# A change to a kernel

A Trainium2 kernel in Tile. Each change is traced through the code before it is run; then its result is given, and at the end why.

## The inputs

From the reference program:

~~~python
D_MODEL = 1024
BATCH = 1
SEQ = 256
DEPTH = 2
CTX_LEN = 256
GRID_W = 64
EPS = 1e-6
FOURIER_GROUPS = 4
FOURIER_GD = 64
FOURIER_W = FOURIER_GROUPS * FOURIER_GD
ATT_HEADS = 8
ATT_KV_HEADS = 2
ATT_GROUP = ATT_HEADS // ATT_KV_HEADS
HEAD_DIM = 64
ATT_W = ATT_HEADS * HEAD_DIM
ATT_KV_W = ATT_KV_HEADS * HEAD_DIM
HG_HEADS = 4
HG_DK = 64
HG_DV = 64
HG_W = HG_HEADS * HG_DK
MIX_W = FOURIER_W + ATT_W + HG_W
OFF_FOURIER = 0
OFF_Q = OFF_FOURIER + FOURIER_W
OFF_K = OFF_Q + ATT_W
OFF_V = OFF_K + ATT_KV_W
OFF_FF = OFF_V + ATT_KV_W
OFF_FB = OFF_FF + HG_W
OFF_I = OFF_FB + HG_W
OFF_HQ = OFF_I + HG_W
OFF_G = OFF_HQ + HG_W
PROJ_W = OFF_G + HG_W
D_FF = -(-8 * D_MODEL // (3 * 256)) * 256
ROPE_THETA = 10000.0
Q_BLOCK = 128
HG_CHUNK = 64
N_MIXERS = 2
A_Q_HEADS = 16
A_KV_HEADS = 4
A_HALF_WINDOW = 128
B_GROUPS = ((128, 1), (512, 4), (2048, 16))
B_Q_HEADS = 8
B_KV_HEADS = 2
D_FF_2 = -(-8 * D_MODEL // (3 * 256)) * 256
A_OUT = A_Q_HEADS * HEAD_DIM
RMS_EPS = 1e-6
def setup_inputs(seed=0):
    out = dict(first_inputs(seed))
    for name, value in second_inputs(seed + 1).items():
        if name != "x":
            out[name + "_2"] = value
    return out
def setup_inputs(seed=0):
    import zlib
    import numpy as np
    out = dict(_drawn_inputs(seed))
    spreads = {}
    factors = {'q_norm': 8.0,
     'k_norm': 8.0,
     'hg_norm': 7.557,
     'final_norm': 2.717,
     'norm_mix_2': 4.686,
     'a_sink_2': 64.0,
     'norm_ffn_2': 3.371}
    for name, (base, spread) in spreads.items():
        noise = np.random.default_rng([zlib.crc32(name.encode()), seed]).standard_normal(out[name].shape)
        drawn = base * np.exp(spread * noise) if base else spread * noise
        out[name] = jnp.asarray(drawn.astype(out[name].dtype))
    for name, factor in factors.items():
        out[name] = (out[name] * factor).astype(out[name].dtype)
    return out
~~~

## The kernel

This version passes the check below. Parts that the changes do not touch are left out, as marked.

~~~python
import math
from contextlib import ExitStack
import numpy as np
import concourse.bacc as bacc
import concourse.bass as bass
import concourse.tile as tile
from concourse import mybir
from concourse.bass_utils import run_bass_kernel_spmd
from concourse.masks import make_identity
F32 = mybir.dt.float32
F32R = mybir.dt.float32r
U32 = mybir.dt.uint32
# ... lines 13 to 16 left out
P = 128
D = 1024
KT = D // P
SEQ = 256
D_FF = 2816
PROJ_W = 2304
EPS = 1e-6
FAR = 2.0**60
LEVELS = (1, 2, 4, 8, 16, 32)
A_SLOPES = [2.0 ** (-8.0 * i / 16) for i in range(1, 17)]
B_SLOPES = [2.0 ** (-8.0 * i / 24) for i in range(1, 25)]
def f32(v):
    return float(np.float32(v))
def shape_constants():
# ... lines 31 to 43 left out
    norm = 1.0 / math.sqrt(SEQ * 64)
# ... lines 45 to 55 left out
    dist = np.abs(n[:, None] - n[None])
# ... lines 57 to 59 left out
    dist = np.abs(tok[:, None] - tok[None])
# ... lines 61 to 71 left out
        "k_dist2": f(d_b23),
    }
class Net:
    def __init__(self, ctx, tc, A, out, taps=None, stop=None):
        self.tc, self.nc, self.A, self.out = tc, tc.nc, A, out
        self.taps, self.stop = taps or {}, stop
        self.uid = 0
        self.tail = 2
# ... lines 80 to 85 stand in the diff
        self.cp = pool("const", 1)
        self.wp = pool("weights", 2)
        self.sp = pool("small", 2)
        self.gps = [pool("gates_a", 1), None]
        self.ps = pool("psum", 2, space=PSUM)
    def t(self, pool, shape, dt, tag, bufs=None):
        self.uid += 1
        kw = {} if bufs is None else {"bufs": bufs}
        return pool.tile(list(shape), dt, tag=tag, name=f"{tag}_{self.uid}", **kw)
    def mm_bank(self):
        return self.t(self.ps, [P, 512], F32, "mm", bufs=4)
    def tr_bank(self):
        return self.t(self.ps, [P, 512], F32, "tr", bufs=2)
    def ac_bank(self):
        return self.t(self.ps, [P, 512], F32, "ac", bufs=1)
    def qk_bank(self):
        return self.t(self.ps, [P, 512], F32, "qk", bufs=1)
    def copy(self, out, in_):
        self.flip ^= 1
        if self.flip:
            self.nc.scalar.copy(out, in_)
        else:
# ... lines 108 to 114 stand in the diff
        mm(out, lh, rl, start=False, stop=False)
        mm(out, ll, rh, start=False, stop=stop)
    def tap(self, name, ap):
        if name in self.taps:
            self.nc.sync.dma_start(out=self.taps[name], in_=ap)
    def setup(self):
        nc, A, cp = self.nc, self.A, self.cp
        self.ident = self.t(cp, [P, P], F32, "ident")
        make_identity(nc, self.ident)
        self.ones = self.t(cp, [P, P], F32, "ones")
        nc.vector.memset(self.ones, 1.0)
        self.mhalf = self.t(cp, [P, 16], F32, "mhalf")
        nc.vector.memset(self.mhalf, -0.5)
        self.cs = self.t(cp, [P, 24], F32, "cs")
        self.bcol = self.t(cp, [P, 6, KT], F32, "bcol")
        with self.tc.tile_pool(name="rows", bufs=1) as rp:
            rows = self.t(rp, [64, P], F32, "rows")
# ... lines 132 to 150 left out
    def setup_late(self):
        nc, A = self.nc, self.A
        self.gcol = self.t(self.cp, [P, 32], F32, "gcol")
        with self.tc.tile_pool(name="rows2", bufs=1) as rp:
            rows = self.t(rp, [40, P], F32, "rows2")
# ... lines 156 to 165 left out
    def load(self, pool, name, shape, src, dt=F32):
# ... lines 167 to 174 left out
    def ada_both(self, pool, j, dests, bufs):
        nc, A = self.nc, self.A
        kind = ("sh", "sc", "g")[j % 3]
        ps = [self.qk_bank(), self.ac_bank()]
# ... lines 179 to 196 left out
        for h in range(2):
# ... lines 198 to 200 left out
            if kind == "g":
                bias = self.t(pool, [P, 512], F32, "adabias", bufs=1)
# ... lines 203 to 209 left out
            else:
# ... lines 211 to 219 left out
                for c in range(2):
                    src = out[:, :8].rearrange("p (k c) -> p c k", c=2)[:, c]
                    nc.vector.scalar_tensor_tensor(
                        dests[c][:, 4 * h : 4 * h + 4],
                        src,
                        1.0 if kind == "sc" else 0.0,
                        self.bcol[:, j, 4 * h : 4 * h + 4],
                        op0=ALU.add,
                        op1=ALU.add,
                    )
    def ada_one(self, pool, w, b, j, pairs):
        nc = self.nc
        kind = ("sh", "sc", "g")[j % 3]
        dests = [self.mod_dest(m, j, pool if c == 1 else None) for m, c in pairs]
        accs = [self.t(pool, [P, D], F32, "acc", bufs=2) for _ in pairs]
        brow = self.t(pool, [1, D], F32, "brow", bufs=1)
        nc.sync.dma_start(out=brow, in_=b[j * D : j * D + D].unsqueeze(0))
        for k in range(KT):
            raw = self.t(pool, [P, D], F32, "adaw", bufs=3)
# ... lines 239 to 250 stand in the diff
            if kind == "g":
                for h in range(2):
                    ps = self.ac_bank()
                    s = slice(h * 512, h * 512 + 512)
                    nc.tensor.matmul(ps, self.ones, acc[:, s], start=True, stop=True)
                    nc.scalar.copy(dest[:, s], ps)
            else:
                junk = self.t(pool, [P, P], F32, "colj", bufs=1)
                cols = self.t(pool, [P, KT], F32, "cols", bufs=2)
                for h in range(2):
                    ps = self.ac_bank()
                    for i in range(4):
                        k = 4 * h + i
                        nc.tensor.transpose(
                            ps[:, i * P : i * P + P], acc[:, k * P : k * P + P], self.ident
                        )
                    for i in range(4):
                        k = 4 * h + i
                        nc.scalar.activation(
                            junk, ps[:, i * P : i * P + P], AF.Copy, accum_out=cols[:, k : k + 1]
                        )
                self.col_out(kind, cols, dest)
    def side_jobs(self, jobs=(), rate=0.0):
        self.jobs, self.rate, self.due = list(jobs), rate, 0.0
    def tick(self, all_=False):
        self.due += self.rate
        while self.jobs and (all_ or self.due >= 1.0):
            self.due -= 1.0
            if next(self.jobs[0], "end") == "end":
                self.jobs.pop(0)
    def mod_tiles(self, name, gates=True):
# ... lines 282 to 285 left out
    def mod_dest(self, mods, j, pool=None):
        cols, g, _ = mods
# ... lines 288 to 291 left out
    def fold_gain(self, mods, i, gi):
        self.nc.vector.tensor_mul(
            mods[0][:, 2 * i + 1], mods[0][:, 2 * i + 1], self.gcol[:, gi * 8 : gi * 8 + 8]
        )
    def rstd(self, ss, n, width, tag):
# ... lines 297 to 301 left out
    def row_rstd(self, x, junk):
        nc = self.nc
        ss = self.t(self.sp, [P, 2], F32, "ss")
        for h in range(2):
            hs = slice(h * 512, h * 512 + 512)
# ... lines 307 to 313 left out
    def norm_t(self, pool, res, pair, sh, sc, hT, col0, permute=False):
        nc = self.nc
        hh, hl = hT
        xns = []
        for tt in pair:
            xn = self.t(pool, [P, D], F32, "xn", bufs=2)
            r = self.row_rstd(res[:, tt], xn)
            for h in range(2):
                hs = slice(h * 512, h * 512 + 512)
                nc.vector.tensor_scalar_mul(xn[:, hs], res[:, tt, hs], r)
            xns.append(xn)
        cs = slice(col0, col0 + 256)
        for k in range(0, KT, 2):
            ps = self.tr_bank().rearrange("p (k t) -> p k t", k=2)
            for i in range(2):
                for tt in range(2):
                    nc.tensor.transpose(
                        ps[:, i, tt * P : tt * P + P],
                        xns[tt][:, (k + i) * P : (k + i) * P + P],
                        self.ident,
                    )
            y = self.t(pool, [P, 2, 256], F32, "ynorm", bufs=2)
            for i in range(2):
                src, dst = ps[:, i], y[:, i]
                if permute:
                    src = src.rearrange("p (c b a) -> p c b a", a=4, b=4)
                    dst = dst.rearrange("p (a b c) -> p c b a", a=4, b=4)
                a, b = sc[:, k + i : k + i + 1], sh[:, k + i : k + i + 1]
                if i == 0:
                    nc.vector.tensor_scalar(dst, src, a, b, op0=ALU.mult, op1=ALU.add)
# ... lines 344 to 349 stand in the diff
        for tt in range(4):
            x = self.t(pool, [P, D], F32, "x0", bufs=2)
            nc.sync.dma_start(out=x, in_=srcs[tt // 2][(tt % 2) * P : (tt % 2) * P + P])
            xn = self.t(pool, [P, D], F32, "xn", bufs=2)
            r = self.row_rstd(x, xn)
            nc.vector.tensor_scalar_mul(xn, x, r)
            for k0 in range(0, KT, 4):
                ps = self.tr_bank()
                for k in range(4):
                    nc.tensor.transpose(
                        ps[:, k * P : k * P + P],
                        xn[:, (k0 + k) * P : (k0 + k) * P + P],
                        self.ident,
                    )
                self.copy(xT[:, k0 : k0 + 4, tt], ps.rearrange("p (k t) -> p k t", k=4))
        yield
        hh, hl = hT
        for k in range(KT):
            y = self.t(pool, [P, 4, P], F32, "ynorm", bufs=3)
            for s in range(2):
                a, b = sc[s][:, k : k + 1], sh[s][:, k : k + 1]
                nc.vector.tensor_scalar(
                    y[:, 2 * s : 2 * s + 2], xT[:, k, 2 * s : 2 * s + 2], a, b,
                    op0=ALU.mult, op1=ALU.add,
                )
            self.split(hh[:, k], hl[:, k], y.rearrange("p t q -> p (t q)"))
    def weights(self, w, k0, kn, n0, nw):
        nc = self.nc
        raw = self.t(self.wp, [P, kn, nw], F32, "raw", bufs=3)
        if callable(w):
            for k in range(kn):
                w(raw[:, k], (k0 + k) * P)
        else:
            nc.sync.dma_start(
# ... lines 384 to 394 stand in the diff
        chunks = [(c0, min(2, kn - c0)) for c0 in range(0, kn, 2)]
        ws = {}
        def chunk(ti, c):
            c0, cn = chunks[c]
            if c not in ws:
                ws[c] = self.weights(w, w0 + c0, cn, n0, nw)
            hi, lo = ws[c]
            ts = slice(toks[ti], toks[ti] + P)
            n = nw if widths is None else widths[ti]
            for k in range(cn):
                kk = ktiles[c0 + k]
                self.mm3(
                    acc[ti][:, :n],
                    xh[:, kk, ts],
                    xl[:, kk, ts],
                    hi[:, k, :n],
                    lo[:, k, :n],
# ... lines 412 to 426 stand in the diff
        xh, xl = xT
        acc = [self.mm_bank() for _ in range(nb)]
        ws = {}
        every = slice(0, 512)
        steps = [(c, every) for c in range(KT // 2)]
        if first:
            n = self.nfirst
            steps = [(c, slice(s, s + 256)) for s in (0, 256) for c in range(n)] + steps[n:]
        for c, ts in steps:
            if c not in ws:
                ws[c] = self.weights(w, 2 * c, 2, n0, nb * P)
                self.tick()
            hi, lo = ws[c]
            for f in range(nb):
                fs = slice(f * P, f * P + P)
                for k in range(2):
                    kk = 2 * c + k
                    self.mm3(
                        acc[f][:, ts], hi[:, k, fs], lo[:, k, fs], xh[:, kk, ts], xl[:, kk, ts],
                        start=kk == 0 and ts.start == 0, stop=kk == KT - 1,
                    )
        return acc
    def residual(self, x, gate, ps, n0, nw):
        nc = self.nc
# ... lines 451 to 461 stand in the diff
        nt = len(toks)
        for nf in parts:
            ah = self.t(pool, [P, nf, nt * P], F32R, "acth", bufs=1)
            al = self.t(pool, [P, nf, nt * P], F32R, "actl", bufs=1)
            for c0 in range(0, nf, 4):
                cn = min(4, nf - c0)
                nw = cn * P
                n0 = (f0 + c0) * P
                wide = nt == 4
                if wide:
                    g = self.gemm_t(hT, wg, n0, cn, first=n0 == 0)
                    nw = 512
                else:
                    g = self.gemm(hT, range(KT), wg, 0, n0, nw, toks)
# ... lines 476 to 484 left out
                for i, (a, s) in enumerate(zip(u, sg)):
# ... lines 486 to 490 left out
                    for q in range(cn):
                        nc.tensor.transpose(
                            ps[:, q * P : q * P + P], s[:, q * P : q * P + P], self.ident
                        )
                    ts = slice(i * P, i * P + P)
                    self.split(
                        ah[:, c0 : c0 + cn, ts],
                        al[:, c0 : c0 + cn, ts],
                        ps[:, :nw].rearrange("p (q t) -> p q t", q=cn),
                    )
            while any(g[1][1] is None for g in gates):
                self.tick(all_=True)
            last = f0 + nf == D_FF // P
            if last:
                self.tick(all_=True)
                self.side_jobs()
            ts = [i * P for i in range(nt)]
            step = 2 if last else nt
# ... lines 509 to 516 stand in the diff
        per = 512 // width
        todo = []
        def turn():
            ps_in, hs, ptile, done = todo.pop(0)
            ps = self.tr_bank()
            with self.tc.issue_after(self.last_scores):
                for i in range(4):
                    self.nc.tensor.transpose(
                        ps[:, i * P : i * P + P], ps_in[:, i * P : i * P + P], self.ident
                    )
            src = ps.rearrange("p (h k q) -> p h k q", h=per, k=nkt)
            if (hs.start // per) % self.ev_share == 0:
                self.nc.vector.tensor_copy(ptile[:, hs], src)
            else:
                self.nc.scalar.copy(ptile[:, hs], src)
            if done is not None:
                done()
        for heads, scores, vs, out, before, alt in groups:
            if before is not None:
                before()
            ptile = self.t(pool, [P, 4, nkt, P], F32, "pt", bufs=self.ptbufs)
            def done(ptile=ptile, vs=vs, out=out, alt=alt):
                out(self.pv(ptile, vs, alt))
            for h0 in range(0, 4, per):
                p = self.softmax(pool, scores, heads[h0 : h0 + per], width, sink)
                todo.append((p, slice(h0, h0 + per), ptile, done if h0 + per == 4 else None))
                if len(todo) > self.lag:
                    turn()
        while todo:
            turn()
    def softmax(self, pool, scores, heads, width, sink):
        nc = self.nc
        per = len(heads)
        bank = self.mm_bank()
# ... lines 551 to 558 left out
        if sink is not None:
            nsk = sink[:, heads[0] : heads[0] + per]
# ... lines 561 to 563 left out
        for i in range(per):
            s = slice(i * width, (i + 1) * width)
            nc.scalar.activation(
# ... lines 567 to 569 left out
                scale=-1.0,
# ... lines 571 to 585 left out
        bank = self.qk_bank() if alt else self.ac_bank()
# ... lines 587 to 593 left out
    def heads_out(self, o, mT, kt0, col0, permuted=None):
# ... lines 595 to 606 left out
        nc, A = self.nc, self.A
        self.gain, self.rc, self.rs = {}, {}, {}
# ... lines 609 to 628 left out
        ss = self.t(pool, [P, 8], F32, "hss")[:, :nh]
        nc.vector.reduce_sum(ss, hv(sq), axis=AX.X)
# ... lines 631 to 658 left out
        kv = k.rearrange("p (h d) -> p h d", d=64)
# ... lines 660 to 677 left out
        ps = self.qk_bank()
# ... lines 679 to 683 left out
        ps = self.qk_bank()
# ... lines 685 to 782 left out
        kn = self.t(pool, [P, 2, 2, P], F32, "hkn")
        ps = self.tr_bank()
# ... lines 785 to 842 left out
        ss = self.t(pool, [P, 8], F32, "hss")
        nc.vector.reduce_sum(ss, v(sq), axis=AX.X)
# ... lines 845 to 848 left out
        ps = self.tr_bank()
# ... lines 850 to 859 left out
        nc, A, cp = self.nc, self.A, self.cp
        rows = self.t(pool, [8, P], F32, "lbrows")
# ... lines 862 to 867 left out
        ps = self.tr_bank()
# ... lines 869 to 884 left out
    def mix1(self, hp, pool, l, hT, late=None):
        nc, A = self.nc, self.A
        w = A["w_in"][l]
        ctx_out = l == 0
        allt, xt = [0, 128, 256, 384], [256, 384]
        outt = allt if ctx_out else xt
        seqs = (0, 1) if ctx_out else (1,)
        with self.tc.tile_pool(name=f"rope{l}", bufs=1) as rt:
# ... lines 893 to 898 left out
        es = ExitStack()
# ... lines 900 to 918 left out
        self.tick(all_=True)
# ... lines 920 to 922 left out
        with self.tc.tile_pool(name=f"hg{l}", bufs=2) as hg:
# ... lines 924 to 941 left out
        ksT = self.t(pool, [P, 2, 2, 512], F32R, "ksT", bufs=1)
        acc = self.gemm(hT, range(KT), w, 0, 768, 256, allt)
# ... lines 944 to 947 left out
        qsT = {s: self.t(pool, [P, 8, 256], F32R, "qsT", bufs=len(seqs)) for s in seqs}
        acc = self.gemm(hT, range(KT), w, 0, 256, 512, outt)
# ... lines 950 to 956 left out
        nt, t0 = len(outt), outt[0] // P
        uf = self.t(pool, [P, nt, 256], F32, "uf", bufs=1)
        gs = self.t(pool, [P, nt, 256], F32, "gs", bufs=1)
        acc = self.gemm(hT, range(KT), w, 0, 0, 256, outt)
        for a, tok in zip(acc, outt):
            self.copy(uf[:, tok // P - t0], a[:, :256])
        acc = self.gemm(hT, range(KT), w, 0, 2048, 256, outt)
# ... lines 964 to 968 left out
        mT = self.halves(hp)
# ... lines 970 to 973 left out
        self.ptbufs = 1
        with self.tc.tile_pool(name=f"att{l}", bufs=2) as ap:
# ... lines 976 to 980 left out
            for seq in seqs:
                nk = 512 if seq else 256
                groups = []
# ... lines 984 to 1000 left out
    def halves(self, hp):
        return (
            self.t(hp, [P, KT, 512], F32R, "hh", bufs=1),
            self.t(hp, [P, KT, 512], F32R, "hl", bufs=1),
        )
# ... lines 1006 to 1016 left out
    def diag(self, pool, slopes):
        nc = self.nc
        n = len(slopes)
        dh = self.t(pool, [P, n, P], F32R, "diagh", bufs=3)
        dl = self.t(pool, [P, n, P], F32R, "diagl", bufs=3)
        for i, s in enumerate(slopes):
            nc.scalar.mul(dh[:, i], self.ident, f32(s))
            nc.vector.scalar_tensor_tensor(
                dl[:, i], self.ident, f32(s), dh[:, i].bitcast(F32),
                op0=ALU.mult, op1=ALU.subtract,
            )
        return dh, dl
    def mix_a(self, pool, hT, mT):
        nc, A = self.nc, self.A
        w = A["a_w_in_2"][0]
        toks = [0, 128]
# ... lines 1033 to 1039 stand in the diff
        dist = self.t(pool, [P, 2, 256], F32R, "dist", bufs=1)
        nc.vector.tensor_copy(dist, raw)
        v = self.t(pool, [P, 2, 256], F32, "v", bufs=1)
        ksT = self.t(pool, [P, 2, 4, 256], F32R, "ksT", bufs=1)
        qsT = self.t(pool, [P, 16, 256], F32R, "qsT", bufs=1)
        acc = self.gemm(hT, range(KT), w, 0, 1024, 512, toks)
# ... lines 1046 to 1058 stand in the diff
                def scores(h, dst, kv=kv, qt=qt):
                    mm = nc.tensor.matmul
                    dh, dl = dgs[kv]
                    mm(dst, dh[:, h % 4], dist[:, qt], start=True, stop=False)
                    mm(dst, dl[:, h % 4], dist[:, qt], start=False, stop=False)
                    q = qsT[:, h, qt * P : qt * P + P]
                    for i in range(2):
                        mm(dst, q, ksT[:, i, kv], start=False, stop=i == 1)
                groups.append((
                    range(4 * kv, 4 * kv + 4),
                    scores,
                    [v[:, k, kv * 64 : kv * 64 + 64] for k in range(2)],
                    lambda o, kv=kv, qt=qt: self.heads_out(o, mT, 2 * kv, qt * P),
# ... lines 1072 to 1087 stand in the diff
        nc.vector.tensor_copy(dist[:, 2], raw2)
        v = self.t(pool, [P, 2, 384], F32, "v", bufs=1)
        ksT = self.t(pool, [P, 2, 6, 256], F32R, "ksT", bufs=1)
        qsT = self.t(pool, [P, 24, 256], F32R, "qsT", bufs=1)
        acc = self.gemm(hT, range(KT), w, 0, 1536, 384, toks)
        for i, a in enumerate(acc):
            self.k_store(pool, a[:, :384], 6, ksT[:, :, :, i * P : i * P + P])
# ... lines 1095 to 1100 stand in the diff
            for gs in ((0, 2), (2, 3)):
                n = (gs[1] - gs[0]) * 256
                load = lambda dst, k: nc.sync.dma_start(
                    out=dst.rearrange("p (g c) -> p g c", c=256),
                    in_=wq[kv, k : k + P, gs[0] : gs[1]],
                )
                acc = self.gemm(hT, range(KT), load, 0, 0, n, toks)
                for i, a in enumerate(acc):
# ... lines 1109 to 1115 stand in the diff
            for qt in range(2):
                qs = slice(qt * P, qt * P + P)
                def scores(h, dst, kv=kv, qt=qt, qs=qs):
                    mm = nc.tensor.matmul
                    segs = [
                        (dst[:, :256], dist[:, qt], slice(0, 256)),
                        (dst[:, 256:384], dist[:, 2, :P], qs),
                        (dst[:, 384:], dist[:, 2, P:], qs),
                    ]
                    for g, (o, db, ks) in enumerate(segs):
                        dh, dl = dgs[kv][g]
                        mm(o, dh[:, h % 4], db, start=True, stop=False)
                        mm(o, dl[:, h % 4], db, start=False, stop=False)
                        q = qsT[:, 12 * kv + 4 * g + h % 4, qs]
                        for i in range(2):
                            mm(o, q, ksT[:, i, 2 * g + kv, ks], start=False, stop=i == 1)
                vs = [(k, kv) for k in range(2)] + [(qt, 2 + kv), (qt, 4 + kv)]
                groups.append((
                    range(4 * kv, 4 * kv + 4),
                    scores,
                    [v[:, k, g * 64 : g * 64 + 64] for k, g in vs],
                    lambda o, kv=kv, qt=qt: self.heads_out(o, mT, 2 * kv, qt * P, permuted=qt),
# ... lines 1138 to 1144 stand in the diff
            g = self.t(pool, [P, D], F32, "fing", bufs=1)
            nc.sync.dma_start(out=g, in_=w.partition_broadcast(P))
            for i, tt in enumerate(tts):
                junk = self.t(pool, [P, D], F32, "finj")
                r = self.row_rstd(x[:, tt], junk)
                o = x[:, tt] if dst is None else junk
                nc.vector.scalar_tensor_tensor(o, x[:, tt], r, g, op0=ALU.mult, op1=ALU.mult)
                if dst is not None:
                    nc.sync.dma_start(out=dst[i * P : i * P + P], in_=o)
    def run(self):
        nc, tc, A = self.nc, self.tc, self.A
        tpool = lambda name, bufs=2: tc.tile_pool(name=name, bufs=bufs)
        self.setup()
        es = ExitStack()
        hp = es.enter_context(tpool("hT", 1))
        m0x, m0c = self.mod_tiles("0x"), self.mod_tiles("0c")
        m1x, m1c = self.mod_tiles("1x"), self.mod_tiles("1c")
        b0, b1 = self.mod_tiles("b0"), self.mod_tiles("b1")
# ... lines 1163 to 1168 left out
        hT = self.halves(hp)
# ... lines 1170 to 1179 left out
        with tpool("mix0", 2) as pool:
            self.mask = self.load(pool, "mask", [P, 7, 64], A["k_mask"], U32)
            mT = self.mix1(hp, pool, 0, hT, late=lambda ap: [both(ap, j, 4) for j in (2, 3, 4)])
        self.gps[1] = es.enter_context(tpool("gates_f", 1))
        rp = es.enter_context(tpool("res", 1))
        res = self.t(rp, [P, 2, D], F32, "resx")
        cpool = ExitStack()
        resc = self.t(cpool.enter_context(tpool("resc", 1)), [P, 2, D], F32, "resc")
        reload(resc, res)
        allt, xt = [0, 128, 256, 384], [256, 384]
        rows = [resc[:, 0], resc[:, 1], res[:, 0], res[:, 1]]
        with tpool("ffn0", 1) as pool, tpool("norm", 1) as np_:
            for i, (r, m) in enumerate(((resc, m0c), (res, m0x))):
                s = slice(2 * i, 2 * i + 2)
                self.out_proj(mT, KT, A["w_out"][0], 0, allt[s], rows[s], [m[1][0]] * 2)
                for t in range(2):
                    self.tap(f"mix0_{2 * i + t}", r[:, t])
                self.norm_t(np_, r, (0, 1), m[0][:, 2], m[0][:, 3], mT, 256 * i)
            self.setup_late()
            self.lower_bounds(np_)
            one = lambda *a: self.ada_one(pool, *a)
            jobs = [one(A["w_ada"][0], A["b_ada"][0], 5, [(m0x, 0), (m0c, 1)])]
# ... lines 1202 to 1208 stand in the diff
                if i == 0:
                    hT = self.halves(hp)
                r, m = ((resc, m1c), (res, m1x))[i]
                for t in range(2):
                    self.tap(f"ffn0_{2 * i + t}", r[:, t])
                self.norm_t(np_, r, (0, 1), m[0][:, 0], m[0][:, 1], hT, 256 * i)
            self.ffn(pool, mT, A["w_gate"][0], A["w_up"][0], A["w_down"][0], allt, rows,
                     [m0c] * 2 + [m0x] * 2, (8, 7, 7), after)
        cpool.close()
# ... lines 1218 to 1282 stand in the diff
    arrays = {k: np.asarray(v) for k, v in inputs.items()}
    arrays.update(shape_constants())
    nc = bacc.Bacc("TRN2", target_bir_lowering=False, num_devices=1)
    A = {
        n: nc.dram_tensor(n, a.shape, mybir.dt.from_np(a.dtype), kind="ExternalInput").ap()
        for n, a in arrays.items()
    }
    out = nc.dram_tensor("out_0_dram", (1, SEQ, D), F32, kind="ExternalOutput").ap()
    with tile.TileContext(nc) as tc, ExitStack() as ctx:
        Net(ctx, tc, A, out).run()
    res = run_bass_kernel_spmd(nc, [arrays], core_ids=[0])
    return res.results[0]["out_0_dram"]
~~~

## The check

Each version is built for the chip and then run in the instruction-level simulator with its race detector on. The run must end, and the outputs must be finite and agree with the reference within bounds. A version can fail by a data race, a semaphore race, a deadlock, NaN or inf, wrong values, a read of memory that it has not written, or a refusal by the build. The simulator fills memory that was never written with NaN and refuses most reads of bytes that still belong to an earlier tile. Tile gives a tile its slot at its first write; tiles of one tag take their slots in the order in which the code first writes them, while other ready work may be reordered; a deadlock over slots is found when the kernel is built. The race detector takes semaphore waits and drains, with what follows from them, as order. Queue order serves between TensorE's matmuls and transposes, except in the row-tile case below; on another engine it does not order a compute instruction's write after an earlier compute instruction's read, whatever the distance. It also counts as data races, when nothing orders them, two engines on one PSUM bank and 32-partition quadrant, reads included; two matmuls from different row tiles of one tiling mode into one bank and quadrant; and two Pool instructions in which different Q7 cores both read or both write the same 16 partitions, the cores being counted from each operand's start partition. A wait on an engine's compute instruction covers its earlier compute instructions. Most reads of SBUF or PSUM bytes last written under another tensor's name are refused, padding included.

## Change 1, to the kernel above

~~~diff
--- before.py
+++ after.py
@@ -80,6 +80,9 @@
         self.pbufs = 2
         self.act_share, self.ev_share, self.lag = 2, 2, 3
         self.nfirst = 3
+        self.more, self.odd = None, 0
+        self.pending, self.pend_at = None, 2
+        self.long_tail, self.head = 3, 3
         self.side_jobs()
         self.flip = 0
         pool = lambda name, bufs, **kw: ctx.enter_context(tc.tile_pool(name=name, bufs=bufs, **kw))
@@ -108,7 +111,7 @@
             self.nc.vector.tensor_copy(out, in_)
     def split(self, hi, lo, src):
         self.nc.scalar.copy(hi, src)
-        self.nc.vector.tensor_sub(lo, src, hi.bitcast(F32))
+        return self.nc.vector.tensor_sub(lo, src, hi.bitcast(F32)).ins
     def mm3(self, out, lh, ll, rh, rl, start, stop):
         mm = self.nc.tensor.matmul
         mm(out, lh, rh, start=start, stop=False)
@@ -239,12 +242,14 @@
             nc.sync.dma_start(out=raw, in_=w[k * P : k * P + P, j * D : j * D + D])
             for acc, (_, c) in zip(accs, pairs):
                 s = self.cs[:, c * 8 + k : c * 8 + k + 1]
-                if k == 0:
-                    nc.vector.tensor_scalar_mul(acc, raw, s)
-                else:
-                    nc.vector.scalar_tensor_tensor(
-                        acc, raw, s, acc, op0=ALU.mult, op1=ALU.add
-                    )
+                with self.tc.issue_after(self.anchor):
+                    if k == 0:
+                        nc.vector.tensor_scalar_mul(acc, raw, s)
+                    else:
+                        nc.vector.scalar_tensor_tensor(
+                            acc, raw, s, acc, op0=ALU.mult, op1=ALU.add
+                        )
+                if k > 0:
                     yield
         for acc, dest in zip(accs, dests):
             nc.vector.tensor_add(acc[0:1], acc[0:1], brow)
@@ -344,6 +349,65 @@
                 else:
                     nc.scalar.activation(dst, src, AF.Identity, scale=a, bias=b)
             self.split(hh[:, k : k + 2, cs], hl[:, k : k + 2, cs], y)
+    def norm_row(self, res, tt, sh, sc, hT, permute=False, gain=None):
+        nc, pool = self.nc, self.more
+        hh, hl = hT
+        x = res[:, tt]
+        xn = self.t(pool, [P, D], F32, "xn", bufs=2)
+        halves = [slice(0, 512), slice(512, D)]
+        ss = self.t(self.sp, [P, 4], F32, "ss")
+        for h, hs in enumerate(halves):
+            for i in range(1 if gain is None else 2):
+                if i == 1:
+                    nc.vector.tensor_mul(x[:, hs], x[:, hs], gain[:, hs])
+                nc.scalar.activation(
+                    xn[:, hs], x[:, hs], AF.Square, scale=1 / 32,
+                    accum_out=ss[:, 2 * i + h : 2 * i + h + 1],
+                )
+        r = self.t(self.sp, [P, 2], F32, "rstd")
+        add = dict(op0=ALU.add, op1=ALU.add)
+        nc.vector.tensor_scalar(r[:, :1], ss[:, 0:1], ss[:, 1:2], EPS, **add)
+        if gain is not None:
+            nc.vector.tensor_scalar(
+                r[:, 1:], r[:, :1], EPS, ss[:, 2:3], op0=ALU.mult, op1=ALU.add
+            )
+            nc.vector.tensor_add(r[:, 1:], r[:, 1:], ss[:, 3:4])
+        nr = 1 if gain is None else 2
+        nc.gpsimd.tensor_tensor(r[:, :nr], r[:, :nr], self.mhalf[:, :nr], op=ALU.pow)
+        rn = r[:, nr - 1 : nr]
+        nc.vector.tensor_scalar_mul(xn[:, halves[0]], x[:, halves[0]], rn)
+        nc.scalar.mul(xn[:, halves[1]], x[:, halves[1]], rn)
+        if gain is not None:
+            nc.scalar.mul(x, x, r[:, :1])
+        def turn():
+            for k in range(0, KT, 4):
+                ps = self.tr_bank().rearrange("p (k t) -> p k t", k=4)
+                for i in range(4):
+                    nc.tensor.transpose(ps[:, i], xn[:, (k + i) * P : (k + i) * P + P], self.ident)
+                for j in (0, 2):
+                    y = self.t(pool, [P, 2, P], F32, "ynorm", bufs=2)
+                    for i in range(2):
+                        kk = k + j + i
+                        src, dst = ps[:, j + i], y[:, i]
+                        if permute:
+                            src = src.rearrange("p (c b a) -> p c b a", a=4, b=4)
+                            dst = dst.rearrange("p (a b c) -> p c b a", a=4, b=4)
+                        a, b = sc[:, kk : kk + 1], sh[:, kk : kk + 1]
+                        if i == 0:
+                            nc.vector.tensor_scalar(dst, src, a, b, op0=ALU.mult, op1=ALU.add)
+                        else:
+                            nc.scalar.activation(dst, src, AF.Identity, scale=a, bias=b)
+                    ks = slice(k + j, k + j + 2)
+                    if permute:
+                        v = lambda m: m[:, ks].rearrange("p k (ab c) -> p k ab c", c=16)[
+                            :, :, :, 8 * tt : 8 * tt + 8
+                        ]
+                        self.split(v(hh), v(hl), y.rearrange("p k (ab c) -> p k ab c", c=8))
+                    else:
+                        ts = slice(tt * P, tt * P + P)
+                        self.split(hh[:, ks, ts], hl[:, ks, ts], y)
+        self.run_pending()
+        self.pending = turn
     def norm_first(self, pool, srcs, sh, sc, hT):
         nc = self.nc
         xT = self.t(pool, [P, KT, 4, P], F32, "xT")
@@ -384,11 +448,27 @@
                 out=raw,
                 in_=w[k0 * P : (k0 + kn) * P, n0 : n0 + nw].rearrange("(k p) n -> p k n", p=P),
             )
-        hi = self.t(self.wp, [P, kn, nw], F32R, "whi", bufs=3)
-        lo = self.t(self.wp, [P, kn, nw], F32R, "wlo", bufs=3)
-        self.split(hi, lo, raw)
+        pool = self.wp
+        if self.more is not None:
+            self.odd ^= 1
+            if self.odd:
+                pool = self.more
+        hi = self.t(pool, [P, kn, nw], F32R, "whi", bufs=3)
+        lo = self.t(pool, [P, kn, nw], F32R, "wlo", bufs=3)
+        self.anchor = self.split(hi, lo, raw)
         return hi, lo
-    def gemm(self, xT, ktiles, w, w0, n0, nw, toks, bank=None, widths=None):
+    def more_weights(self, name=None):
+        if self.more is not None:
+            self.more_pool.__exit__(None, None, None)
+            self.more = None
+        if name is not None:
+            self.more_pool = self.tc.tile_pool(name=name, bufs=3, side="right")
+            self.more, self.odd = self.more_pool.__enter__(), 0
+    def run_pending(self):
+        if self.pending is not None:
+            f, self.pending = self.pending, None
+            f()
+    def gemm(self, xT, ktiles, w, w0, n0, nw, toks, bank=None, widths=None, after=None):
         xh, xl = xT
         acc = [(bank or self.mm_bank)() for _ in toks]
         kn = len(ktiles)
@@ -412,15 +492,35 @@
                     start=c0 + k == 0,
                     stop=c0 + k == kn - 1,
                 )
-        last = len(chunks) - self.tail
-        for c in range(last):
-            for ti in range(len(toks)):
+        n, nt = len(chunks), len(toks)
+        long = self.more is not None and nt == 2
+        tail = min(n, self.long_tail if long else self.tail)
+        head = 0
+        if self.pending is not None:
+            if long and n > 2:
+                head = min(self.head, n - tail)
+            else:
+                self.run_pending()
+        for ti in range(nt if head else 0):
+            for c in range(head):
+                chunk(ti, c)
+                if ti == 0:
+                    self.tick()
+                if c + 1 == self.pend_at:
+                    self.run_pending()
+            self.run_pending()
+        for c in range(head, n - tail):
+            for ti in range(nt):
                 chunk(ti, c)
             self.tick()
-        for ti in range(len(toks)):
-            for c in range(max(last, 0), len(chunks)):
+        for ti in range(nt):
+            for c in range(n - tail, n):
+                if c == n - 1 and ti == nt - 1:
+                    self.run_pending()
                 chunk(ti, c)
-        for _ in range(min(self.tail, len(chunks))):
+            if after is not None:
+                after(ti, acc[ti])
+        for _ in range(tail):
             self.tick()
         return acc
     def gemm_t(self, xT, w, n0, nb, first=False):
@@ -451,11 +551,13 @@
         tmp = self.t(self.sp, [P, 512], F32, "rtmp")
         nc.vector.tensor_mul(tmp[:, :nw], ps[:, :nw], gate[:, n0 : n0 + nw])
         nc.vector.tensor_add(x[:, n0 : n0 + nw], x[:, n0 : n0 + nw], tmp[:, :nw])
-    def out_proj(self, xT, nk, w, w0, toks, targets, gates):
+    def out_proj(self, xT, nk, w, w0, toks, targets, gates, after=None):
         for n0 in (0, 512):
-            acc = self.gemm(xT, range(nk), w, w0, n0, 512, toks)
-            for a, x, g in zip(acc, targets, gates):
-                self.residual(x, g, a, n0, 512)
+            def done(i, a, n0=n0):
+                self.residual(targets[i], gates[i], a, n0, 512)
+                if n0 and after is not None:
+                    after(i)
+            self.gemm(xT, range(nk), w, w0, n0, 512, toks, after=done)
     def ffn(self, pool, hT, wg, wu, wd, toks, targets, gates, parts, after=None):
         nc = self.nc
         f0 = 0
@@ -509,8 +611,11 @@
             for i in range(0, nt, step):
                 s = slice(i, i + step)
                 rows = [g[1][1] for g in gates[s]]
-                self.out_proj((ah, al), nf, wd, f0, ts[s], targets[s], rows)
-                if last and after is not None:
+                self.out_proj(
+                    (ah, al), nf, wd, f0, ts[s], targets[s], rows,
+                    after if last and nt == 2 else None,
+                )
+                if last and nt == 4:
                     after(i // 2)
             f0 += nf
     def attention(self, pool, groups, nkt, width, sink=None):
@@ -1033,7 +1138,7 @@
         nsk = self.t(pool, [P, 16], F32, "nsk", bufs=1)
         nc.sync.dma_start(out=nsk, in_=A["a_sink_2"][0].partition_broadcast(P))
         nc.vector.tensor_scalar_mul(nsk, nsk, -1.0)
-        raw = self.t(pool, [P, 2, 256], F32, "prob", bufs=self.pbufs)
+        raw = self.t(pool, [P, 2, 256], F32, "knat", bufs=1)
         nc.sync.dma_start(
             out=raw, in_=A["k_dist"].rearrange("(q p) (s n) -> s p q n", p=P, s=2)[0]
         )
@@ -1046,13 +1151,18 @@
         for i, a in enumerate(acc):
             self.k_store(pool, a[:, :256], 4, ksT[:, :, :, i * P : i * P + P])
             self.copy(v[:, i], a[:, 256:])
+        self.more_weights()
+        with self.tc.tile_pool(name="atta", bufs=2) as ap:
+            self.mix_a_heads(pool, ap, hT, mT, dist, ksT, qsT, v, nsk)
+    def mix_a_heads(self, pool, ap, hT, mT, dist, ksT, qsT, v, nsk):
+        nc, w, toks = self.nc, self.A["a_w_in_2"][0], [0, 128]
         dgs = {}
         def before(kv):
             if kv % 2 == 0:
                 acc = self.gemm(hT, range(KT), w, 0, kv * 256, 512, toks)
                 for i, a in enumerate(acc):
                     self.q_split(pool, a, qsT[:, 4 * kv : 4 * kv + 8], i * P)
-            dgs[kv] = self.diag(pool, A_SLOPES[4 * kv : 4 * kv + 4])
+            dgs[kv] = self.diag(ap, A_SLOPES[4 * kv : 4 * kv + 4])
         groups = []
         for kv in range(4):
             for qt in range(2):
@@ -1072,16 +1182,16 @@
                     (lambda kv=kv: before(kv)) if qt == 0 else None,
                     qt == 1,
                 ))
-        self.attention(pool, groups, 2, 256, sink=nsk)
+        self.attention(ap, groups, 2, 256, sink=nsk)
     def mix_b(self, pool, hT, mT):
         nc, A = self.nc, self.A
         w = A["b_w_in_2"][0]
         toks = [0, 128]
-        raw = self.t(pool, [P, 2, 256], F32, "prob", bufs=self.pbufs)
+        raw = self.t(pool, [P, 2, 256], F32, "knat", bufs=1)
         nc.sync.dma_start(
             out=raw, in_=A["k_dist"].rearrange("(q p) (s n) -> s p q n", p=P, s=2)[1]
         )
-        raw2 = self.t(pool, [P, 256], F32, "prob", bufs=self.pbufs)
+        raw2 = self.t(pool, [P, 256], F32, "knat", bufs=1)
         nc.sync.dma_start(out=raw2, in_=A["k_dist2"])
         dist = self.t(pool, [P, 3, 256], F32R, "dist", bufs=1)
         nc.vector.tensor_copy(dist[:, :2], raw)
@@ -1095,6 +1205,11 @@
         acc = self.gemm(hT, range(KT), w, 0, 1920, 384, toks)
         for i, a in enumerate(acc):
             self.copy(v[:, i], a[:, :384])
+        self.more_weights()
+        with self.tc.tile_pool(name="attb", bufs=2) as ap:
+            self.mix_b_heads(pool, ap, hT, mT, dist, ksT, qsT, v)
+    def mix_b_heads(self, pool, ap, hT, mT, dist, ksT, qsT, v):
+        nc, w, toks = self.nc, self.A["b_w_in_2"][0], [0, 128]
         wq = w[:, :1536].rearrange("k (g v c) -> v k g c", g=3, v=2)
         dgs = {}
         def before(kv):
@@ -1109,7 +1224,7 @@
                     h0 = 12 * kv + 4 * gs[0]
                     self.q_split(pool, a[:, :n], qsT[:, h0 : h0 + n // 64], i * P)
             dgs[kv] = [
-                self.diag(pool, B_SLOPES[8 * g + 4 * kv : 8 * g + 4 * kv + 4]) for g in range(3)
+                self.diag(ap, B_SLOPES[8 * g + 4 * kv : 8 * g + 4 * kv + 4]) for g in range(3)
             ]
         groups = []
         for kv in range(2):
@@ -1138,7 +1253,38 @@
                     (lambda kv=kv: before(kv)) if qt == 0 else None,
                     qt == 1,
                 ))
-        self.attention(pool, groups, 4, 512)
+        self.attention(ap, groups, 4, 512)
+    def sides(self, hT):
+        return tuple(h[:, :, :256] for h in hT), tuple(h[:, :, 256:] for h in hT)
+    def mixer_end(self, name, mT, nk, wout, res, m, hT, wf, jobs, rate, hp, nxt):
+        tc, A = self.tc, self.A
+        xr = [res[:, 0], res[:, 1]]
+        toks = [0, 128]
+        self.more_weights(f"more{name}")
+        with tc.tile_pool(name=f"ffn{name}", bufs=1) as pool:
+            gain = None
+            if name == "1":
+                gain = self.t(pool, [P, D], F32, "fing")
+                self.nc.sync.dma_start(out=gain, in_=A["final_norm"].partition_broadcast(P))
+            else:
+                self.fold_gain(m, 1, 2 + int(name[1]))
+            def to_ffn(tt):
+                self.tap(f"mix{name}_{tt}", xr[tt])
+                self.norm_row(res, tt, m[0][:, 2], m[0][:, 3], hT)
+            self.out_proj(mT, nk, wout, 0, toks, xr, [m[1][0]] * 2, to_ffn)
+            self.side_jobs([self.ada_one(pool, *a) for a in jobs], rate)
+            def to_next(tt):
+                if nxt is not None:
+                    m2, li = nxt
+                    if tt == 0:
+                        self.fold_gain(m2, 0, li)
+                        self.buf = self.halves(hp)
+                    self.norm_row(
+                        res, tt, m2[0][:, 0], m2[0][:, 1], self.sides(self.buf)[0],
+                        permute=li == 1, gain=gain,
+                    )
+                self.tap(f"ffn{name}_{tt}", xr[tt])
+            self.ffn(pool, hT, *wf, toks, xr, [m] * 2, (11, 11), to_next)
     def final_norm(self, x, w, tts, dst=None):
         nc, tc = self.nc, self.tc
         with tc.tile_pool(name="fin", bufs=2) as pool:
@@ -1202,7 +1348,7 @@
             for j in range(6):
                 pairs = [(m1x, 0), (m1c, 1)] if j < 2 else [(m1x, 0)]
                 jobs.append(one(A["w_ada"][1], A["b_ada"][1], j, pairs))
-            jobs += [one(A["ada_w_2"][0], A["ada_b_2"][0], j, [(b0, 2)]) for j in range(5)]
+            jobs += [one(A["ada_w_2"][0], A["ada_b_2"][0], j, [(b0, 2)]) for j in range(4)]
             self.side_jobs(jobs, 1.6)
             def after(i):
                 nonlocal hT
@@ -1218,65 +1364,30 @@
         with tpool("mix1", 2) as pool:
             self.mask = self.load(pool, "mask", [P, 7, 64], A["k_mask"], U32)
             mT = self.mix1(hp, pool, 1, hT)
-        xr = rows[2:]
-        self.out_proj(mT, KT, A["w_out"][1], 0, xt, xr, [m1x[1][0]] * 2)
-        for i in range(2):
-            self.tap(f"mix1_{i}", xr[i])
-        if self.stop == "mix1":
+        left, right = self.sides(mT)
+        ada2 = [(A["ada_w_2"][l], A["ada_b_2"][l], j, [(m, 2)])
+                for l, m in ((0, b0), (1, b1)) for j in range(6)]
+        self.mixer_end(
+            "1", right, KT, A["w_out"][1], res, m1x, left,
+            (A["w_gate"][1], A["w_up"][1], A["w_down"][1]), ada2[4:9], 0.75, hp, (b0, 0),
+        )
+        for li, m in enumerate((b0, b1)):
+            if self.stop in ("mix1", "ffn1", "mixb0", "ffnb0"):
+                break
+            left, right = self.sides(self.buf)
+            self.ptbufs, self.qbufs, self.pbufs = 2, 1, (5, 3)[li]
+            with tpool(f"mixb{li}", 2) as pool:
+                (self.mix_a, self.mix_b)[li](pool, left, right)
+            wi = A["ffn_w_in_2"][li]
+            self.mixer_end(
+                f"b{li}", right, (8, 4)[li], A[("a_w_out_2", "b_w_out_2")[li]][0], res, m, left,
+                (wi[:, :D_FF], wi[:, D_FF:], A["ffn_w_out_2"][li]),
+                ada2[9:] if li == 0 else [], 0.45, hp, (b1, 1) if li == 0 else None,
+            )
+        self.more_weights()
+        if self.stop is not None:
             es.close()
             return
-        with tpool("ffn1", 1) as pool:
-            hT = self.halves(hp)
-            with tpool("norm", 1) as np_:
-                self.norm_t(np_, res, (0, 1), m1x[0][:, 2], m1x[0][:, 3], hT, 256)
-            one = lambda *a: self.ada_one(pool, *a)
-            jobs = [one(A["ada_w_2"][0], A["ada_b_2"][0], 5, [(b0, 2)])]
-            jobs += [one(A["ada_w_2"][1], A["ada_b_2"][1], j, [(b1, 2)]) for j in range(3)]
-            self.side_jobs(jobs, 0.5)
-            self.ffn(pool, hT, A["w_gate"][1], A["w_up"][1], A["w_down"][1], xt, xr,
-                     [m1x] * 2, (11, 11))
-        self.final_norm(res, A["final_norm"], (0, 1))
-        for i in range(2):
-            self.tap(f"ffn1_{i}", xr[i])
-        if self.stop == "ffn1":
-            es.close()
-            return
-        for li, (m, win, wout) in enumerate((
-            (b0, A["a_w_in_2"], A["a_w_out_2"][0]),
-            (b1, A["b_w_in_2"], A["b_w_out_2"][0]),
-        )):
-            self.fold_gain(m, 0, li)
-            self.fold_gain(m, 1, 2 + li)
-            buf = self.halves(hp)
-            left = tuple(h[:, :, :256] for h in buf)
-            right = tuple(h[:, :, 256:] for h in buf)
-            self.ptbufs, self.qbufs, self.pbufs = 2, (1, 1)[li], (5, 3)[li]
-            with tpool("norm", 1) as np_:
-                self.norm_t(np_, res, (0, 1), m[0][:, 0], m[0][:, 1], left, 0, permute=li == 1)
-            with tpool(f"mixb{li}", 2) as pool:
-                (self.mix_a, self.mix_b)[li](pool, left, right)
-            self.out_proj(right, 8 if li == 0 else 4, wout, 0, [0, 128], xr, [m[1][0]] * 2)
-            for i in range(2):
-                self.tap(f"mixb{li}_{i}", xr[i])
-            if self.stop == f"mixb{li}":
-                es.close()
-                return
-            with tpool(f"ffnb{li}", 1) as pool:
-                with tpool("norm", 1) as np_:
-                    self.norm_t(np_, res, (0, 1), m[0][:, 2], m[0][:, 3], left, 0)
-                wi = A["ffn_w_in_2"][li]
-                if li == 0:
-                    self.side_jobs(
-                        [
-                            self.ada_one(pool, A["ada_w_2"][1], A["ada_b_2"][1], j, [(b1, 2)])
-                            for j in range(3, 6)
-                        ],
-                        0.4,
-                    )
-                self.ffn(pool, left, wi[:, :D_FF], wi[:, D_FF:], A["ffn_w_out_2"][li], [0, 128],
-                         xr, [m] * 2, (11, 11))
-            for i in range(2):
-                self.tap(f"ffnb{li}_{i}", xr[i])
         self.final_norm(res, A["final_norm_2"], (0, 1), dst=self.out[0])
         es.close()
 def kernel(**inputs):
~~~

### Trace

1. The diff in order:
   - `__init__`: new fields `pending`, `pend_at = 2`, `long_tail, head = 3, 3`, `more`, `odd`.
   - `split` returns the vector instruction, and `ada_one` queues its vector work behind `self.anchor`.
   - `norm_row` is new: tags `xn` and `ynorm` in `self.more`, `ss` and `rstd` in the small pool, a `tr` bank, and a deferred closure `turn`.
   - `weights` alternates `whi`/`wlo` between `wp` and `more`; `more_weights` and `run_pending` are new.
   - `gemm` gains a head phase, a longer tail and `after`; `out_proj` and `ffn` pass `after` on.
   - `mix_a`/`mix_b`: constants move to tag `knat`, the `more` pool closes midway, and heads use an `atta` or `attb` pool.
   - `mixer_end` and `sides` replace the straight-line body of `run`; the `ada` jobs are redistributed.

2. Does `ada_one` still sum all the rows? At k=0 it multiplies and does not yield, then k=1..7 add and yield. `raw` has bufs=3 and acc is one tile per pair. `self.anchor` is set by any earlier `weights`, and the jobs tick only after one. The edge points at an instruction already traced, so no cycle of dependencies alone follows.

3. Weight slots. In a long gemm with kn=11, chunks = 6, tail = 3, head = min(3, 3) = 3. Six chunks are spread over `wp` (3) and `more` (3). The head holds chunks 0, 1, 2 for ti=0 and ti=1; the tail holds 3, 4, 5. Every allocation has an older chunk whose readers precede it or a free slot. With `more` None, tail = 2 against 3 slots. No slot cycle appears here.

4. Arithmetic of `norm_row` with gain. Square at scale 1/32 sums x²/1024, so column 0 of r holds s+EPS. Column 1 holds (s+EPS)*EPS + s', with s' taken after the gain. To the power -0.5 that equals r0 times the second rstd, since dividing r0²s'+EPS by r0² gives s'+EPS(s+EPS). `xn` uses column 1 and x is scaled by column 0 afterwards. The values agree with two consecutive norms. The `pow` runs on Pool over SBUF operands only, which suits an engine that cannot reach PSUM.

5. Pool lifetime. `turn` captures `more` and `xn`. The closure for tt=1 of the last `to_next` is left pending when `ffn` returns. The `more` pool is closed only in `mix_a`/`mix_b`, after their first gemms, so the closure runs before the close.

6. Jobs. `ada2[4:9]` is b0 j=4, 5 and b1 j=0..2; `ada2[9:]` is b1 j=3..5. With `range(4)` in ffn0, all twelve are covered once. `fold_gain` for b1 slot 0 occurs in `to_next`, after `tick(all_=True)` in the last part.

7. When do the closures run? In the last `out_proj`, n0=512: `after(0)` calls `norm_row` for tt=0 and sets pending to turn0. At c = n-1, ti = 1, `run_pending` issues turn0. `after(1)` then leaves turn1 pending. The next gemm must issue turn1 before anything reads turn1's columns.

8. The unpermuted consumer, `mix_a`: `gemm(hT, range(KT), w, 0, 1024, 512, toks)`. n = 4, long is true, tail = 3, head = min(3, 1) = 1. At ti=0, chunk(0, 0) reads columns 0:128, written by turn0. `c + 1 == self.pend_at` is 1 == 2, false, so `run_pending` comes after the inner loop. chunk(1, 0) then reads 128:256, written by turn1. Without permutation, columns 0:128 depend on turn0 alone, so this is sound. The first gate gemm of each ffn in `mixer_end` has KT=8 as well and follows the same path.

9. The permuted consumer, `mix_b`. `mixer_end` for b0 passes `nxt = (b1, 1)`, so `permute=li == 1` is true. The store view is `"p k (ab c) -> p k ab c", c=16` sliced `8 * tt : 8 * tt + 8`. The column is ab*16 + c.
   - turn0 writes c = 0..7: columns 0–7, 16–23, ..., 240–247.
   - turn1 writes c = 8..15: columns 8–15, 24–31, ..., 248–255.

   So columns 0:128 hold 64 from turn0 and 64 from turn1. Does any line issue turn1 before ti=0 reads them?

10. Between the loop head and the first gemm of `mix_b` stand only the constant loads, the `dist` copies and the tile calls. `more_weights()` comes after the K and V gemms, and does not run the closure anyway. The first gemm is `self.gemm(hT, range(KT), w, 0, 1536, 384, toks)`. `self.more` is still `moreb0`, nt = 2, n = 4, tail = 3, head = 1. `run_pending` in the else branch is skipped. chunk(0, 0) issues `mm3` with `xh[:, kk, 0:128]` and `xl[:, kk, 0:128]` for kk = 0, 1. Only after that does the line `self.run_pending()` issue turn1.

11. What do columns 8–15 hold then? `self.buf = self.halves(hp)` allocated new `hh` and `hl` tiles at tt == 0 in bufs=1 slots, and turn0 alone has written them. The slots previously held the b0 buffer. Tile follows dependencies in program order, so the matmul waits for turn0 but not for a write that comes later; turn1 becomes a write after this read. The read therefore meets bytes of the new tile never written, still owned by the earlier tile. Step 8's argument does not extend to this case.

12. Other places, briefly. The `tr` transposes in `turn` fill one 512-column bank and accumulate nothing. `knat` with bufs=1 is read by the `dist` copies before reuse. The SBUF total cannot be formed, since many tiles are in omitted lines.

13. Weighing. The misordered read in `mix_b` is fixed by program order and occurs on every schedule. Nothing earlier in the printed lines fails. The forecast is a refused read of bytes that the new `hh`/`hl` tile has not yet received; had the read been allowed, it would have produced wrong K values.

Verdict before the run: it reads memory that it has not written, or goes out of bounds (chance of passing: 4 in 100).

### Result

The version read memory that it had not written, or went out of bounds.

~~~text
RuntimeError: Attempt to read data for sbuf tensor hh_2509_12856 (id: 1875) accessed memory that's potentially conflicting with
  - hh_1960_10065 (line 97, 
~~~

## Trying a fix

Steps 9 to 11 found this fault: `hh_2509` is the permuted buffer that `mix_b` reads before turn1 stores its columns, and `hh_1960` is the likely previous owner of that slot. Line 97 is the `pool.tile` return in `t`; the message is cut after it.

~~~diff
--- before.py
+++ after.py
@@ -1200,4 +1200,5 @@
         ksT = self.t(pool, [P, 2, 6, 256], F32R, "ksT", bufs=1)
         qsT = self.t(pool, [P, 24, 256], F32R, "qsT", bufs=1)
+        self.run_pending()
         acc = self.gemm(hT, range(KT), w, 0, 1536, 384, toks)
         for i, a in enumerate(acc):
~~~

Both closures now store all 256 permuted columns before the first K matmul. The `more` pool is still open, and only its `ynorm` and a `tr` bank are taken. With nothing pending, head is 0 and the tail's 3 chunks fit 6 weight slots. The unpermuted consumers keep their deferral. The remaining risk is a second fault in the `mix_b` heads, the last ffn or the race report, which the early stop could have hidden. Chance of passing: 82 in 100.

The patched version passed the check.

The run confirms the cause: with both closures issued before the first K gemm, the check passes; the patched version was not run on a chip. The patch cures the fault. It gives up, in `mix_b` alone, the overlap of the second `turn` with the first chunk's matmuls. A call in `gemm` before `for ti in range(nt if head else 0):` would also cure it, but would take that overlap from the unpermuted consumers too.

## Why change 1 failed

The rule comes from the code and the check: a dependency reaches only writes already traced, and most reads of another tile's leftover bytes, this matmul's among them, are refused. Before the change, `norm_t` wrote both token tiles before `mix_b` was called. A chip would be harmed too: the code makes the write follow the read, so the first chunk of the first K projection multiplies stale data for its first token tile (not run).

The trace in hindsight. Steps 9 to 11 decided it, and the result bears them out: the column split, head = 1 and the late `run_pending` recount correctly.

Step 5 is false in "closed only in `mix_a`/`mix_b`": `run` also calls `self.more_weights()` after the loop. No closure is pending there, because `nxt` is None for the last block.

Step 3 is false in giving the gemms with kn = 11 a head of 3. `head` leaves 0 only when a closure is pending at the gemm's start, and the gemm that follows the `norm_row` calls always has KT = 8, so the kn = 11 gemms run with head = 0. Its conclusion of no slot cycle stands, since their six chunks have six slots and the patched version builds.

Step 12 is loose on `knat`: in `mix_b` the code writes `raw2` by DMA before the line that copies `raw`, with bufs=1. The copy of `raw` does not need `raw2`, so no cycle shows in the printed lines. The patched version keeps those lines and passes.

The SBUF total rested on left-out lines; the patched version settles that the build fits.

To carry over. When a change defers a tile's last write into a later consumer, list the bytes that the deferred part writes, here columns in the permuted layout as well, and check that no read that needs them is traced before it.
